# A change to a kernel

A Trainium2 kernel in raw Bass. Each change is traced through the code before it is run; then its result is given, and at the end why.

## The inputs

From the reference program:

~~~python
D_MODEL = 1024
BATCH = 1
SEQ = 256
DEPTH = 2
DEC_BATCH = 8
DEC_SEQ = 1
PAST_LEN = 1024
PAGE_SIZE = 128
N_ATTN_LAYERS = (DEPTH + 1) // 2
N_SSM_LAYERS = DEPTH // 2
RMS_EPS = 1e-6
MLA_HEADS = 16
QK_NOPE = 64
QK_ROPE = 32
V_DIM = 64
Q_RANK = 384
KV_RANK = 256
MLA_IN = Q_RANK + KV_RANK + QK_ROPE
ROPE_THETA = 10000.0
ATTN_SCALE = (QK_NOPE + QK_ROPE) ** -0.5
Q_BLOCK = 128
D_INNER = 2 * D_MODEL
SSM_HEAD_DIM = 64
SSM_HEADS = D_INNER // SSM_HEAD_DIM
SSM_GROUPS = 4
D_STATE = 128
CONV_W = 4
CONV_DIM = D_INNER + 2 * SSM_GROUPS * D_STATE
SSM_IN = D_INNER + CONV_DIM + SSM_HEADS
SSD_CHUNK = 128
DT_MIN = 0.001
DT_MAX = 0.1
D_FF = 2816
N_EXPERTS = 8
TOP_K = 2
D_FF_EXPERT = 2816
kernel_name = 'hybrid_mla_mamba2_moe_adaln_step'
F32 = jnp.float32
~~~

The reference program's inputs, by name, type and shape:

~~~text
x_prompt: float32 [1, 256, 1024]
x_sample: float32 [8, 1, 1024]
c_prompt: float32 [1, 1024]
c_sample: float32 [8, 1024]
cache_kv_latent: float32 [1, 80, 128, 256]
cache_k_rope: float32 [1, 80, 128, 32]
page_table: int32 [8, 8]
state_ssm: float32 [1, 8, 32, 64, 128]
state_conv: float32 [1, 8, 3, 3072]
w_ada: float32 [2, 1024, 6144]
b_ada: float32 [2, 6144]
norm_mix_g: float32 [2, 1024]
norm_ffn_g: float32 [2, 1024]
norm_final_g: float32 [1024]
mla_w_in: float32 [1, 1024, 672]
mla_q_norm_g: float32 [1, 384]
mla_kv_norm_g: float32 [1, 256]
mla_w_qb: float32 [1, 384, 1536]
mla_w_kvb: float32 [1, 256, 2048]
mla_w_o: float32 [1, 1024, 1024]
ssm_w_in: float32 [1, 1024, 5152]
ssm_conv_w: float32 [1, 4, 3072]
ssm_conv_b: float32 [1, 3072]
ssm_dt_bias: float32 [1, 32]
ssm_a_log: float32 [1, 32]
ssm_d: float32 [1, 32]
ssm_norm_g: float32 [1, 2048]
ssm_w_out: float32 [1, 2048, 1024]
ffn_w_gate: float32 [1, 1024, 2816]
ffn_w_up: float32 [1, 1024, 2816]
ffn_w_down: float32 [1, 2816, 1024]
moe_w_router: float32 [1, 1024, 8]
moe_w_gate: float32 [1, 8, 1024, 2816]
moe_w_up: float32 [1, 8, 1024, 2816]
moe_w_down: float32 [1, 8, 2816, 1024]
~~~

## The kernel

This version passes the check below. Parts that the changes do not touch are left out, as marked.

~~~python
from contextlib import ExitStack
import concourse.bass as bass
from concourse import mybir
F32 = mybir.dt.float32
I32 = mybir.dt.int32
ALU = mybir.AluOpType
ACT = mybir.ActivationFunctionType
AX = mybir.AxisListType.X
ds = bass.ds
P = 128
D = 1024
DC = D // P
TP = 256
NB = 8
T = TP + NB
TOKS = [(0, 128), (128, 128), (256, NB)]
EPS = 1e-6
H = 16
NOPE, ROPE, VD = 64, 32, 64
QK = NOPE + ROPE
QR, KVR = 384, 256
QC, KC = QR // P, KVR // P
SCALE = QK ** -0.5
PAST, PAGE = 1024, 128
NPG = PAST // PAGE
DI = 2048
IC = DI // P
SH, SP_, SG, SN = 32, 64, 4, 128
HG = SH // SG
# ... lines 30 to 33 left out
NE = 8
CAPH, CAPL = 128, 64
CAPS = CAPH + CAPL
ROUNDS = -(-T // CAPH)
NP = NE // 2
# ... lines 39 to 49 left out
    order = []
# ... lines 51 to 64 left out
    before = len(range(t % MS, MOE, NS)) if t % MS < NS else 0
# ... lines 66 to 68 left out
C_ID, C_ONE, C_U, C_UX, C_CAUSAL, C_IOTA = 0, 128, 256, 384, 512, 640
# ... lines 70 to 73 left out
C_SEL = C_TIE + NE
C_TOK = C_SEL + 9
C_ALL = C_TOK + 3
V_BADA, V_GMIX, V_GFFN = 0, 96, 112
# ... lines 78 to 83 stand in the diff
    return 16 * (n // NS + 1)
def ada1_pairs(h):
    return range(h * 12 // H, (h + 1) * 12 // H)
def build(nc, a, o):
    ctx = ExitStack()
    def sb(name, shape, dt=F32, c=None):
        return (c or ctx).enter_context(nc.sbuf_tensor(name, shape, dt))
    def sem(name):
        return ctx.enter_context(nc.semaphore(name))
    bank = [ctx.enter_context(nc.psum_tensor(f"bank{i}", [P, 512], F32)) for i in range(8)]
# ... lines 94 to 101 left out
    small = sb("small", [P, DC, NB])
    eps = sb("eps", [P, 2])
    ring = sb("ring", [P, NS, SLOT])
    ident = cst[:, C_ID:C_ID + P]
    ones = cst[:, C_ONE:C_ONE + P]
# ... lines 107 to 115 left out
    wkvb = sb("wkvb", [P, KC, 2 * D], c=c1)
    latcache = sb("latcache", [P, 4, NPG, KVR + ROPE], c=c1)
    wqb = latcache[:, 0:2, :, :].rearrange("p a b c -> p (a b c)")[:, 0:QC * H * QK].rearrange(
# ... lines 119 to 151 left out
    pages = sb("pages", [1, NB * NPG], I32, c=c1)
# ... lines 153 to 155 left out
    c2 = ExitStack()
    actT = sb("actT", [P, FC, T], c=c2)
# ... lines 158 to 163 stand in the diff
    convbuf = sb("convbuf", [P, 4 * (3 + T) + 2 * TP], c=c3)
    raw = convbuf[:, 0:4 * (3 + T)].rearrange("p (u t) -> p u t", u=4)
    acc = convbuf[:, 4 * (3 + T):].rearrange("p (u t) -> p u t", u=2)
    coff = convbuf[:, 0:8 * P].rearrange("p (u q t) -> p u q t", u=2, q=4)
    ecum = convbuf[:, 8 * P:12 * P].rearrange("p (q t) -> p q t", q=4)
    stT = sb("stT", [P, CVC, NB, 3], c=c3)
    usbuf = sb("usbuf", [P, CVC, 3 + 3 * NB], c=c3)
    usv = usbuf[:, :, :].rearrange("p c t -> p (c t)")
    tail = usv[:, 0:CVC * (3 + NB)].rearrange("p (c t) -> p c t", c=CVC)
    usy = usv[:, CVC * (3 + NB):CVC * (3 + 2 * NB)].rearrange("p (c t) -> p c t", c=CVC)
    ust = usv[:, CVC * (3 + 2 * NB):].rearrange("p (c t) -> p c t", c=CVC)
    btok = usv[:, 0:2 * P].rearrange("p (t n) -> p t n", t=2)
    cbT = usv[:, 2 * P:4 * P].rearrange("p (t n) -> p t n", t=2)
    dtbuf = sb("dtbuf", [P, 3, T], c=c3)
    dtw, dta, dtb = (dtbuf[:, i, :] for i in range(3))
    hin = dtbuf[:, :, :].rearrange("p i t -> p (i t)")[:, 0:512]
    dtT = sb("dtT", [P, T], c=c3)
# ... lines 181 to 187 stand in the diff
    segs = sb("segs", [P, 32 * P], c=c3)
# ... lines 189 to 195 stand in the diff
    st = sb("st", [P, 2, IC, SN], c=c3)
    wide = sb("wide", [P, 4 * T], c=c3)
    uout = wide[:, 0:8 * SN].rearrange("p (c n) -> p c n", c=8)
# ... lines 199 to 209 stand in the diff
    comb = sb("comb", [P, 3, NE], c=c4)
    slotix = sb("slotix", [P, 3, NE], c=c4)
    r1 = sb("r1", [P, 3], c=c4)
    r2 = sb("r2", [P, 3], c=c4)
    cnt = sb("cnt", [P, NE], c=c4)
# ... lines 215 to 238 left out
    yeH = sb("yeH", [P, D], c=c4)
    yeL = sb("yeL", [P, D], c=c4)
    ringx = sb("ringx", [P, MS - NS, SLOT], c=c4)
    hrow = nc.dram_tensor("hrow", [T, D], F32, kind="Internal").ap()
    hgrow = sb("hgrow", [P, 2, D], c=c4)
    rowix = [sb(f"rowix{i}", [P, 1], I32, c=c4) for i in range(2)]
# ... lines 245 to 258 stand in the diff
      heads_copied heads_turned lora_products lora_scalar lora_vector osamp_copied router_done start_in
      start_turned weights_ready zeroed""".split()
    s = {name: sem(name) for name in names}
    ring_ready = [sem(f"ring_ready{i}") for i in range(NS)]
# ... lines 263 to 269 stand in the diff
    wg0 = a["ffn_w_gate"][0].rearrange("(c p) n -> p c n", p=P)
    wu0 = a["ffn_w_up"][0].rearrange("(c p) n -> p c n", p=P)
# ... lines 272 to 299 left out
    def _(sp):
        def fill(slot, dst, src):
            sp.dma_start(dst, src).then_inc(ring_ready[slot], 16)
        def fill8(n, dst_cols, src, extra=0):
            sp.wait_ge(s["units"], extra * 2 + unit(n - NS))
            fill(n % NS, slot8(n)[:, 0:src.shape[1], 0:dst_cols], src)
        def ada(layer, base, first, last):
            for j in range(2 * (last - first)):
                n = base + j
                if n >= NS:
                    sp.wait_ge(s["units"], unit(n - NS))
                col = 512 * (first + j // 2)
                fill(n % NS, slot4(n), wada[layer, :, 4 * (j % 2):4 * (j % 2) + 4, col:col + 512])
        sp.dma_start(cn[0:1, :], a["c_prompt"]).then_inc(s["start_in"], 16)
        sp.dma_start(cn[1:9, :], a["c_sample"]).then_inc(s["start_in"], 16)
        sp.dma_start(cst[:], a["consts"]).then_inc(s["start_in"], 16)
        sp.dma_start(vn[0:96, 0, :], a["b_ada"].rearrange("l (r p) -> (l r) p", p=P)).then_inc(s["vecs_in"], 16)
        sp.dma_start(vn[96:112, 0, :], a["norm_mix_g"].rearrange("l (r p) -> (l r) p", p=P)).then_inc(s["vecs_in"], 16)
        sp.dma_start(vn[112:128, 0, :], a["norm_ffn_g"].rearrange("l (r p) -> (l r) p", p=P)).then_inc(s["vecs_in"], 16)
        sp.dma_start(vn[0:96, 1, :], a["ssm_conv_w"][0].rearrange("k (r p) -> (k r) p", p=P)).then_inc(s["vecs_in"], 16)
        sp.dma_start(vn[96:120, 1, :], a["ssm_conv_b"][0].rearrange("(r p) -> r p", p=P)).then_inc(s["vecs_in"], 16)
        sp.dma_start(vn[120:128, 1, :], a["norm_final_g"].rearrange("(r p) -> r p", p=P)).then_inc(s["vecs_in"], 16)
        sp.dma_start(vn[0:3, 2, :], a["mla_q_norm_g"][0].rearrange("(r p) -> r p", p=P)).then_inc(s["vecs_in"], 16)
        sp.dma_start(vn[3:5, 2, :], a["mla_kv_norm_g"][0].rearrange("(r p) -> r p", p=P)).then_inc(s["vecs_in"], 16)
        sp.dma_start(vn[5:21, 2, :], a["ssm_norm_g"][0].rearrange("(r p) -> r p", p=P)).then_inc(s["vecs_in"], 16)
        sp.dma_start(xn[:, 0:2, :], a["x_prompt"][0].rearrange("(c p) d -> p c d", p=P)).then_inc(s["x_in"], 16)
        sp.dma_start(xn[0:NB, 2, :], a["x_sample"].rearrange("b s d -> (b s) d")).then_inc(s["x_in"], 16)
        ada(0, ADA0, 0, 4)
        for j, w in enumerate((256, 256, 160)):
            fill8(IN0 + j, w, win0[:, :, 256 * j:256 * j + w])
        ada(0, ADAR, 4, 12)
# ... lines 331 to 337 stand in the diff
            load_pages(sp, b, lat_of(b), rope_of(b))
        sp.wait_ge(s["olat_group"], 2)
        with sp.Fori(0, 2) as i:
            for j in range(4):
                for w, src in enumerate((wg0, wu0)):
                    fill8(GU + 2 * j + w, 256, src[:, :, ds(i * 1024 + 256 * j, 256)], i * NS)
        for j in range(8, 11):
            for w, src in enumerate((wg0, wu0)):
# ... lines 346 to 355 left out
        for j in range(8):
            n = WOUT + j
            sp.wait_ge(s["units"], unit(n - NS))
            fill(n % NS, ring[:, n % NS, :].rearrange("p (c n) -> p c n", c=IC), wout_d[:, :, P * j:P * (j + 1)])
        sp.wait_ge(s["router_done"], 4)
        rounds = sp.value_load(rnd[0:1, 0:1], min_val=1, max_val=ROUNDS)
        with sp.Fori(0, rounds) as r:
            for p in range(NP):
                expert = {"heavy": sp.value_load(ids[0:1, p:p + 1], min_val=0, max_val=NE - 1),
                          "light": sp.value_load(ids[0:1, NP + p:NP + p + 1], min_val=0, max_val=NE - 1)}
                for tile in MOE_TILES[p * (MT // NP):(p + 1) * (MT // NP)]:
                    _, who, kind, g, i = tile
# ... lines 368 to 372 left out
                    else:
                        rows = SLOT // width
                        src = (mg if kind == "gate" else mu)[ds(e, 1), :, rows * i:rows * (i + 1), f0:f0 + width]
                    sp.wait_ge(s["moe_used"], r * MT + (t + 1))
                    sp.dma_start(moe_slot(t).rearrange("p (c n) -> p c n", c=rows),
                                 src.rearrange("a p c n -> (a p) c n")).then_inc(moe_ready[t % MS], 16)
    @block.gpsimd
# ... lines 380 to 395 stand in the diff
                g.wait_ge(s["ada_turned"], 24)
            if b == 0:
# ... lines 398 to 406 left out
                g.dma_start(o[5][0].rearrange("b s r -> (b s) r"), ltok[0:NB, 2, KVR:]).then_inc(s["out_done"], 16)
        g.wait_ge(s["out_done"], 64)
# ... lines 409 to 416 stand in the diff
            g.dma_start(st[:, b], sview[b]).then_inc(st_loaded[b], 16)
        g.dma_start(o[9][0][:, 0:2, :], a["state_conv"][0][:, 1:3, :]).then_inc(s["out_done"], 16)
# ... lines 419 to 437 stand in the diff
        g.wait_ge(s["rows_out"], 48)
        g.wait_ge(s["router_done"], 4)
# ... lines 440 to 449 left out
        for t in range(2):
            g.wait_ge(s["yout_scalar"], t + 1)
            g.wait_ge(s["rows_copied"], DC + 6 + t + 1)
            g.dma_start(o[0][0, t * P:(t + 1) * P, :], yout[:, t, :]).then_inc(s["out_done"], 16)
        g.wait_ge(s["yout_scalar"], 3)
        g.wait_ge(s["rows_copied"], DC + 9)
# ... lines 456 to 458 left out
    def _(pe):
        mm = pe.matmul
        def tile_ready(n, more=0):
            pe.wait_ge(ring_ready[n % NS], more + ready_value(n))
        def square_sum(k, c):
            pe.wait_ge(s["sq_ready"], k * DC + c + 1)
            mm(bank[SQUARES[k]][:, 0:T], ones, squares(k, c), start=c == 0, stop=c == DC - 1).then_inc(s["ss_ready"], 1)
# ... lines 466 to 492 left out
        def ada_turn(u, out, copied):
            pe.wait_ge(s["ada_copied"], copied)
            for q in range(4):
                m = mm(out[q], adaS[:, u, q * P:(q + 1) * P], cst[:, C_SEL:C_SEL + 9], start=True, stop=True)
            m.then_inc(s["ada_turned"], 1)
        for c in range(DC):
            square_sum(0, c)
        pe.wait_ge(s["cond_silu"], 1)
# ... lines 501 to 524 left out
        for b_, c_, n_ in ((6, QC, KC), (5, 0, QC)):
            for k in range(n_):
# ... lines 527 to 533 stand in the diff
            for k in range(KC):
# ... lines 535 to 538 left out
        for t, (t0, tn) in enumerate(TOKS):
# ... lines 540 to 634 left out
        for g_ in range(2):
# ... lines 636 to 762 left out
        for c in (DC - 2, DC - 1):
# ... lines 764 to 770 stand in the diff
                m = pe.transpose(bank[4 + n][:, 24 * c:24 * c + 24], stn[:, cc * P:(cc + 1) * P], ident[0:24, 0:24])
# ... lines 772 to 774 left out
        for k in range(DC):
            m = mm(bank[6][0:SH, 0:T], slot8(DTW)[:, k, 0:SH], hT[:, k, :], start=k == 0, stop=k == DC - 1)
# ... lines 777 to 798 left out
        pe.wait_ge(s["us_silu"], 1)
        for n in range(2):
            if n == 0:
                pe.wait_ge(s["tail_copied"], 6)
            for q in range(4):
                m = pe.transpose(bank[4 + n][0:NB, q * P:(q + 1) * P], bcT[:, 4 * n + q, TP:T], ident)
            m.then_inc(s["heads_turned"], 1)
        pe.wait_ge(s["weights_ready"], 2)
        W17 = 2 * NB + 1
        for h in range(SH):
            m = mm(bank[7][(h % 2) * 64:(h % 2) * 64 + 64, W17 * (h // 2):W17 * (h // 2 + 1)], ident[0:SH, h:h + 1].to_broadcast([SH, 64]),
                   exr[0:SH, :], start=True, stop=True)
        m.then_inc(s["heads_turned"], 1)
# ... lines 812 to 826 stand in the diff
                if t == 0 and g_ > 0:
                    pe.wait_ge(s["y_ready"], 2 * g_)
                for q in range(4):
# ... lines 830 to 836 stand in the diff
            for t in range(2):
                m = mm(bank[7][:, (2 + t) * P:(3 + t) * P], bcT[:, g_, t * P:(t + 1) * P], bcT[:, SG + g_, t * P:(t + 1) * P], start=True, stop=True)
# ... lines 839 to 853 left out
            mm(bank[7][:, :], btok[:, 0, :], xdt[:, 2, :], start=True, stop=True).then_inc(s["hin_done"], 1)
            pe.wait_ge(s["hin_copied"], g_ + 1)
# ... lines 856 to 859 left out
            m.then_inc(s["hlast_done"], 1)
            for half in range(2):
                pe.wait_ge(s["seg_ready"], 4 * g_ + 2 * half + 2)
                pe.wait_ge(s["coff_ready"], 2 * g_ + half + 1)
                b_ = bank[4 + half]
                for q in range(4):
# ... lines 866 to 869 left out
                    mm(b_[rows, c0_:c0_ + P], xdt[:, 0, x0], gseg[:, half, 0, q, :], start=True, stop=True, skip_group_check=True)
# ... lines 871 to 889 stand in the diff
                m = mm(bank[4 + t][0:tn, 0:NE], hT[:, k, t0:t0 + tn], wr[:, k, :], start=k == 0, stop=k == DC - 1)
# ... lines 891 to 893 left out
        for n in range(6):
            t, half = n // 2, n % 2
            tn = TOKS[t][1]
            if n >= 4:
                pe.wait_ge(s["rows_copied"], DC + n - 3)
# ... lines 899 to 901 left out
            m.then_inc(s["rows_turned"], 1)
# ... lines 903 to 913 left out
        pe.wait_ge(s["rows_copied"], DC + 6)
# ... lines 915 to 1043 left out
        for n in range(6):
# ... lines 1045 to 1052 left out
            m.then_inc(s["rows_turned"], 1)
    @block.scalar
    def _(act):
        f = act.activation
        def square(k, c):
            if k == 1 and c >= QC + KC:
                act.wait_ge(s["ss_ready"], k * DC + c - (QC + KC) + 1)
            f(squares(k, c), xT[:, c, :], ACT.Square).then_inc(s["sq_ready"], 1)
        def deviation(k):
            act.wait_ge(s["ss_ready"], (k + 1) * DC)
            f(rvar[:], bank[SQUARES[k]][:, 0:T], ACT.Sqrt, scale=1.0 / D, bias=eps[:, 0:1]).then_inc(s["std_ready"], 1)
        def shift_in(k, layer, shift):
            for c in range(DC):
                act.wait_ge(s["h_scaled"], k * (DC + 1) + c + 2)
                f(hT[:, c, 0:TP], hT[:, c, 0:TP], ACT.Identity, bias=mod[:, layer, shift * DC + c, 0:1]).then_inc(s["h_ready"], 1)
# ... lines 1068 to 1073 stand in the diff
                    act.wait_ge(s["rows_copied"], c + 1)
                square(k, c)
# ... lines 1076 to 1079 left out
        f(scT[:, :, 0:9], bank[4][:, 0:9 * DC].rearrange("p (c n) -> p c n", c=DC), ACT.Silu).then_inc(s["cond_silu"], 1)
        norm_act(0, 0, 0)
        for m in range(6):
            act.wait_ge(s["units"], unit(IN0 + m // 2, m % 2))
            if m < 5:
                f(projT[:, m, :], bank[m % 4][:, 0:T], ACT.Copy).then_inc(s["in0_copied"], 1)
            else:
                f(krT[64:96, 0, :], bank[m % 4][64:96, 0:T], ACT.Copy).then_inc(s["in0_copied"], 1)
        act.wait_ge(s["in0_copied"], 6)
        f(hT[:, 0:5, :], projT[:], ACT.Square).then_inc(s["lora_scalar"], 1)
        for i, (b_, width) in enumerate(((6, KVR), (5, QR))):
            act.wait_ge(s["lora_products"], 2 + i)
            f(hT[:, b_, :], bank[b_][:, 0:T], ACT.Sqrt, scale=1.0 / width, bias=eps[:, 0:1]).then_inc(s["lora_scalar"], 1)
        for n in range(4):
            act.wait_ge(s["v_done"], n + 1)
            f(vtok[:, n // 2, 512 * (n % 2):512 * (n % 2 + 1)], bank[n][:], ACT.Copy).then_inc(s["v_copied"], 1)
        for h in range(H):
            act.wait_ge(s["q_done"], h + 1)
            f(qT[0:QK, h, :], bank[h % 2][0:QK, 0:T], ACT.Copy).then_inc(s["q_copied"], 1)
            act.wait_ge(s["k_done"], h + 1)
            f(kT[0:NOPE, h, :], bank[2][64 * (h % 2):64 * (h % 2) + NOPE, 0:TP], ACT.Copy).then_inc(s["k_copied"], 1)
# ... lines 1101 to 1103 left out
            f(wkT[:, h % 2, :], bank[6][0:NOPE, 0:KVR], ACT.Copy).then_inc(s["wk_copied"], 1)
# ... lines 1105 to 1120 left out
        for g_ in range(2):
            for j in range(4):
# ... lines 1123 to 1128 left out
                for n in range(4):
                    c, half, i = n // 2, n % 2, 4 * b + n
                    act.wait_ge(s["lat_turned"], i + 1)
                    f(latT[:, b % 2, c, 512 * half:512 * (half + 1)], bank[4 + i % 2][:], ACT.Copy).then_inc(s["lat_copied"], 1)
# ... lines 1133 to 1137 left out
            f(sampP[:, PAST:PAST + NB], s8[:], ACT.Exp, bias=nm1[:], scale=SCALE, accum_out=ssum3[:, 2:3]).then_inc(s["samp_exp"], 1)
# ... lines 1139 to 1153 left out
        for c in range(CVC):
# ... lines 1155 to 1159 left out
            f(raw[:, c % 4, 3:3 + T], bank[c % 4][:, 0:T], ACT.Copy).then_inc(s["conv_copied"], 1)
# ... lines 1161 to 1163 left out
        def z_act(n0, n1):
            for n in range(n0, n1):
# ... lines 1166 to 1172 stand in the diff
        f(dtT[0:SH, :], dta[0:SH, :], ACT.Ln).then_inc(s["dt_scalar"], 1)
        z_act(0, 2)
        act.wait_ge(s["weights_ready"], 1)
        f(feat[0:SH, 2:5, :], feat[0:SH, 2:5, :], ACT.Exp).then_inc(s["feat_exp"], 1)
        z_act(2, 4)
        act.wait_ge(s["us_ready"], 1)
        f(xcT[:, :, TP:T], usy[:, 0:IC, :], ACT.Silu)
        f(bcT[:, :, TP:T], usy[:, IC:CVC, :], ACT.Silu).then_inc(s["us_silu"], 1)
        act.wait_ge(s["heads_copied"], 3)
        f(expd[:, :, NB:2 * NB], expd[:, :, NB:2 * NB], ACT.Exp).then_inc(s["us_silu"], 1)
        for g_ in range(SG):
            for n in range(4 * g_, 4 * g_ + 4):
# ... lines 1185 to 1188 left out
                if n % 2:
                    if n > 1:
                        act.wait_ge(s["coff_ready"], n // 2)
                    f(ecum, bank[6][:].rearrange("p (q t) -> p q t", q=4), ACT.Exp).then_inc(s["ecum_exp"], 1)
            act.wait_ge(s["hin_done"], g_ + 1)
            f(hin, bank[7][:], ACT.Copy).then_inc(s["hin_copied"], 1)
            act.wait_ge(s["hlast_done"], g_ + 1)
            if g_:
                act.wait_ge(s["hlast_out"], 16 * g_)
            f(hout, bank[7][:].rearrange("p (q n) -> p q n", q=4), ACT.Copy).then_inc(s["hlast_copied"], 1)
            act.wait_ge(s["hlast_copied"], g_ + 1)
            act.dma_start(o[6][0, 0, HG * g_:HG * (g_ + 1)].rearrange("(q j) p n -> (j p) q n", j=2), hout).then_inc(s["hlast_out"], 16)
            z_act(*Z_BEHIND[g_])
            act.wait_ge(s["zy_ready"], g_ + 1)
# ... lines 1203 to 1213 stand in the diff
        f(eps[:, 1:2], eps[:, 0:1], ACT.Exp)
        act.wait_ge(s["router_done"], 1)
        f(prob[:], rt[0][:], ACT.Exp).then_inc(s["rt_exp"], 1)
        for n in range(6):
            t, half = n // 2, n % 2
            tn = TOKS[t][1]
            act.wait_ge(s["rows_turned"], DC + n + 1)
            f(htok[0:tn, t, 512 * half:512 * (half + 1)], bank[n % 4][0:tn, :], ACT.Copy).then_inc(s["rows_copied"], 1)
        act.wait_ge(s["router_done"], 4)
        rounds = act.value_load(rnd[0:1, 0:1], min_val=1, max_val=ROUNDS)
        def gathered(n):
            for i in range(4):
                act.wait_ge(s["gathered"], n * 4 + (i + 1))
                f(hg[:, 2 * i:2 * i + 2, :], bank[i % 2][:, 0:2 * CAPS].rearrange("p (j t) -> p j t", j=2), ACT.Copy).then_inc(s["hg_ready"], 1)
        with act.Fori(0, rounds) as r:
            for p in range(NP):
# ... lines 1230 to 1232 left out
                for g, (_, width) in enumerate(GROUPS):
# ... lines 1234 to 1240 left out
                    f(turnH[:, 0:width // P, :], bank[3][:, 0:width].rearrange("p (q t) -> p q t", t=P), ACT.Copy).then_inc(s["moe_copied"], 1)
                act.wait_ge(s["moe_used"], r * MT + moe_done(p, "heavy", "down", NG - 1))
                for half in range(2):
                    f(yeH[:, 512 * half:512 * (half + 1)], bank[4 + half][:], ACT.Copy).then_inc(s["ye_ready"], 1)
                act.wait_ge(s["moe_used"], r * MT + moe_done(p, "light", "down", NG - 1))
                for half in range(2):
                    f(yeL[:, 512 * half:512 * (half + 1)], bank[6 + half][:], ACT.Copy).then_inc(s["ye_ready"], 1)
# ... lines 1248 to 1257 left out
    def _(v):
        steps = [0]
        def link(ins):
            steps[0] += 1
            ins.then_inc(s["dve_step"], 1)
            v.wait_ge(s["dve_step"], steps[0])
# ... lines 1264 to 1298 left out
        v.tensor_copy(vec[:], bank[5][:, 0:V_ALL]).then_inc(s["ada_copied"], 2)
        for c in range(DC):
            v.wait_ge(s["rows_turned"], c + 1)
            v.tensor_copy(xT[:, c, :], bank[c % 4][:, 0:T]).then_inc(s["rows_copied"], 1)
# ... lines 1303 to 1308 left out
            v.tensor_copy(adaS[:, q % 2, :], bank[4 + q % 2][:]).then_inc(s["ada_copied"], 1)
# ... lines 1310 to 1312 left out
        for i, (b_, c0_, c1_) in enumerate(((6, QC, QC + KC), (5, 0, QC))):
            v.wait_ge(s["lora_scalar"], 2 + i)
            link(v.reciprocal(hT[:, b_, :], hT[:, b_, :]))
            for c in range(c0_, c1_):
                ins = v.scalar_tensor_tensor(out=projT[:, c, :], in0=projT[:, c, :], scalar=vec[:, V_QG + c:V_QG + c + 1],
# ... lines 1318 to 1339 left out
                v.tensor_copy(adaS[:, (h // 2) % 2, :], bank[3][:]).then_inc(s["ada_copied"], 1)
# ... lines 1341 to 1365 left out
                v.tensor_copy(adaS[:, p % 2, :], bank[3 + 4 * (p % 2)][:]).then_inc(s["ada_copied"], 1)
# ... lines 1367 to 1374 left out
        for g_ in range(2):
# ... lines 1376 to 1393 left out
            for n in range(3):
                v.wait_ge(s["samp_pt_turned"], 3 * g_ + n + 1)
                if n < 2:
                    ins = v.tensor_copy(sampPT[:, 4 * n:4 * n + 4, :], bank[4 + n][:].rearrange("p (q t) -> p q t", q=4))
                else:
                    ins = v.tensor_copy(sampPT[0:NB, NPG, :], bank[6][0:NB, 0:P])
# ... lines 1400 to 1410 left out
        with v.Fori(0, FC // 2) as j:
            for q in range(2):
                v.wait_ge(s["gate_silu"], j * 2 + (q + 1))
                v.wait_ge(s["units"], j * 4 + unit(GU + 1, q))
                v.tensor_tensor(actT[:, ds(j * 2 + q, 1), :], sgate[:, q:q + 1, :], bank[2 + q][:, 0:T].unsqueeze(1), ALU.mult).then_inc(s["act_ready"], 1)
# ... lines 1416 to 1433 left out
            v.scalar_tensor_tensor(out=a_, in0=r_[:, 3:3 + TP], scalar=w[3], in1=a_, op0=ALU.mult, op1=ALU.add).then_inc(s["conv_summed"], 1)
        v.wait_ge(s["conv_summed"], CVC)
# ... lines 1436 to 1442 stand in the diff
        v.wait_ge(s["dt_scalar"], 1)
        v.tensor_scalar(A, B_, 1.0, None, ALU.add).then_inc(s["dt_vector"], 1)
# ... lines 1445 to 1461 left out
        v.tensor_scalar(feat[0:SH, 3, :], feat[0:SH, 2, :], e1, None, ALU.add).then_inc(s["weights_ready"], 1)
        v.tensor_copy(exr[0:SH, 0:NB], L[:, TP:T])
        v.tensor_copy(exr[0:SH, NB:2 * NB], X[:, TP:T])
        v.tensor_copy(exr[0:SH, 2 * NB:], hp_[0:SH, 2:3]).then_inc(s["weights_ready"], 1)
# ... lines 1466 to 1468 left out
        v.tensor_tensor(feat[0:SH, 4, :], feat[0:SH, 4, :], feat[0:SH, 1, :], ALU.mult).then_inc(s["weights_ready"], 1)
# ... lines 1470 to 1476 left out
            v.wait_ge(s["tail_turned"], n + 1)
            v.tensor_copy(cvtok[0:3 + NB, 512 * n:512 * (n + 1)], bank[4 + n % 2][0:3 + NB, :]).then_inc(s["tail_copied"], 1)
# ... lines 1479 to 1513 stand in the diff
            if hv == 0:
# ... lines 1515 to 1520 stand in the diff
            for t in range(2):
                v.wait_ge(s["xt_turned"], 2 * g_ + t + 1)
                src = bank[4 + t][:].rearrange("p (h x) -> p h x", h=HG)
                for slot, kind in (((0, 0), (2, 2), (3, 3)) if t == 0 else ((1, 1), (4, 4))):
                    ins = v.tensor_tensor(xdt[:, slot, :].rearrange("p (h x) -> p h x", h=HG), src,
                                          bc(wtok[:, kind, HG * g_:HG * (g_ + 1)], [P, HG, SP_]), ALU.mult)
            ins.then_inc(s["xdt_ready"], 1)
# ... lines 1528 to 1531 left out
            def seg(n):
# ... lines 1533 to 1536 left out
                for q in range(4):
                    hh = HG * g_ + 4 * half + q
                    ins = v.tensor_scalar(dseg[:, n % 2, q, :], bank[6][:, q * P:(q + 1) * P], wtok[:, 5 + t, hh:hh + 1], 0.0,
                                          ALU.subtract, ALU.min)
                ins.then_inc(s["seg_min"], 1)
            def weigh(n):
# ... lines 1543 to 1545 left out
                if t:
                    v.wait_ge(s["ecum_exp"], n // 2 + 1)
                    v.tensor_tensor(coff[:, half], ecum, mid(bcT[:, SG + g_, P:TP], 4), ALU.mult).then_inc(s["coff_ready"], 1)
# ... lines 1549 to 1564 stand in the diff
                    c = 4 * g_ + 2 * half + q
                    ins = v.scalar_tensor_tensor(out=xcT[:, c, 0:TP], in0=xcT[:, c, 0:TP], scalar=expd[:, c, 2 * NB:2 * NB + 1],
                                                 in1=bank[4 + half][:, q * TP:(q + 1) * TP], op0=ALU.mult, op1=ALU.add)
# ... lines 1568 to 1594 stand in the diff
        v.memset(sgL[:], 0.0).then_inc(s["moe_act"], 1)
# ... lines 1596 to 1600 left out
        for t, (_, tn) in enumerate(TOKS):
            ins = v.tensor_copy(rt[1][0:tn, t, :], bank[4 + t][0:tn, 0:NE])
# ... lines 1603 to 1617 left out
        link(v.scalar_tensor_tensor(out=rt[2][:], in0=rt[1][:], scalar=-2.0, in1=prob[:], op0=ALU.mult, op1=ALU.add))
# ... lines 1619 to 1629 left out
        link(v.scalar_tensor_tensor(out=keys[:], in0=bank[7][:, 3 * NE:4 * NE], scalar=float(NE), in1=cst[:, C_TIE:C_TIE + NE],
                                    op0=ALU.mult, op1=ALU.add))
# ... lines 1632 to 1646 left out
        for rows, t0, t1 in ((P, 0, 2), (NB, 2, 3)):
            ins = v.tensor_scalar(slotix[0:rows, t0:t1, :], slotix[0:rows, t0:t1, :], -1.0, None, ALU.add)
# ... lines 1649 to 1654 left out
        def picks(p):
            for t, (t0, tn) in enumerate(TOKS):
                v.tensor_scalar(pick[0:tn, t, 0:CAPH], iota[0:tn], slots[0:tn, t, p:p + 1], None, ALU.is_equal)
                ins = v.tensor_scalar(pick[0:tn, t, CAPH:CAPS], iota[0:tn, 0:CAPL], slots[0:tn, t, NP + p:NP + p + 1], None, ALU.is_equal)
            ins.then_inc(s["pick_ready"], 1)
        def weighted(p):
            for t, (t0, tn) in enumerate(TOKS):
                v.tensor_scalar(pickw[0:tn, t, 0:P], iota[0:tn], slots[0:tn, t, p:p + 1], combs[0:tn, t, p:p + 1], ALU.is_equal, ALU.mult)
                ins = v.tensor_scalar(pickw[0:tn, t, P:2 * P], iota2[0:tn], slots[0:tn, t, NP + p:NP + p + 1],
# ... lines 1664 to 1715 left out
            v.tensor_copy(yout[0:tn, t, 512:1024], bank[(3 + t) % 4][0:tn, :]).then_inc(s["rows_copied"], 1)
# ... lines 1717 to 1761 left out
~~~

## The check

Each version is built for the chip and then run in the instruction-level simulator with its race detector on. The run must end, and the outputs must be finite and agree with the reference within bounds. A version can fail by a data race, a semaphore race, a deadlock, NaN or inf, wrong values, a read of memory that it has not written, or a refusal by the build. The simulator fills memory that was never written with NaN and refuses most reads of bytes that still belong to an earlier tile.

## Change 1, to the kernel above

~~~diff
--- before.py
+++ after.py
@@ -78,6 +78,7 @@
 V_CW, V_CB, V_GFIN = 128, 224, 248
 V_QG, V_KVG, V_SNG = 256, 259, 261
 V_ALL = 277
+RENEW = [NB - 2, NB - 1] + list(range(NB - 2))
 def unit(n, q=1):
     return 2 * n + q + 1
 def ready_value(n):
@@ -158,6 +159,7 @@
     sgate = sb("sgate", [P, 2, T], c=c2)
     c2.close()
     c3 = ExitStack()
+    wr = sb("wr", [P, DC, NE], c=c3)
     xcT = sb("xcT", [P, IC, T], c=c3)
     bcT = sb("bcT", [P, 2 * SG, T], c=c3)
     sz = sb("sz", [P, IC, T], c=c3)
@@ -181,7 +183,8 @@
     dtA = sb("dtA", [P, T], c=c3)
     hp_ = sb("hp_", [P, 4], c=c3)
     feat = sb("feat", [P, 7, P], c=c3)
-    wtok = sb("wtok", [P, 7, SH], c=c3)
+    wtok = sb("wtok", [P, 8, SH], c=c3)
+    bcdot = wtok[:, 7, :].rearrange("p (g b) -> p g b", g=SG)
     exr = sb("exr", [P, 2 * NB + 1], c=c3)
     expd = sb("expd", [P, IC, 2 * NB + 1], c=c3)
     xdt = sb("xdt", [P, 5, 512], c=c3)
@@ -189,7 +192,6 @@
     dseg = segs[:, 0:8 * P].rearrange("p (u q t) -> p u q t", u=2, q=4)
     eseg = segs[:, 8 * P:16 * P].rearrange("p (u q t) -> p u q t", u=2, q=4)
     gseg = segs[:, 16 * P:32 * P].rearrange("p (u v q t) -> p u v q t", u=2, v=2, q=4)
-    outn = segs[:, 0:2 * T].rearrange("p (u t) -> p u t", u=2)
     cvtok = segs[0:3 + NB, 0:CVC * P]
     hout = stT[:, :, :, :].rearrange("p c b k -> p (c b k)")[:, 0:4 * P].rearrange("p (q n) -> p q n", q=4)
     bctok = sb("bctok", [NB, D], c=c3)
@@ -199,11 +201,17 @@
     ysT = sb("ysT", [P, IC, NB], c=c3)
     xds = sb("xds", [P, IC, NB], c=c3)
     stn = sz[:, :, :].rearrange("p c t -> p (c t)")[0:3 * NB, 0:CVC * P]
-    sqi = wide[:, :].rearrange("p (c t) -> p c t", c=4)
+    sqi = [z.rearrange("p (c t) -> p c t", c=4) for z in (wide[:, :], segs[:, 16 * P:16 * P + 4 * T])]
+    outn = segs[:, 16 * P + 4 * T:16 * P + 6 * T].rearrange("p (u t) -> p u t", u=2)
+    xbc = usv[:, 4 * P:5 * P].rearrange("p (c b) -> p c b", c=IC)
+    xflat = xcT[:, :, :].rearrange("p c t -> p (c t)")
+    renewed = [z.rearrange("p (c n) -> p c n", c=IC) for z in (xflat[:, 0:IC * SN], xflat[:, IC * SN:2 * IC * SN], segs[:, 0:IC * SN])]
+    brow = [xdt[:, i, :] for i in range(5)] + [convbuf[:, 512 * i:512 * (i + 1)] for i in range(3)]
+    bcd = nc.dram_tensor("bcd", [NB, D], F32, kind="Internal").ap()
     c3.close()
     c4 = ExitStack()
+    sb("wr_kept", [P, DC, NE], c=c4)
     htok = sb("htok", [P, 3, D], c=c4)
-    wr = sb("wr", [P, DC, NE], c=c4)
     prob = sb("prob", [P, 3, NE], c=c4)
     rt = [sb(f"rt{i}", [P, 3, NE], c=c4) for i in range(4)]
     msk = sb("msk", [P, 3, NE], c=c4)
@@ -245,14 +253,14 @@
     index_log = nc.dram_tensor("index_log", [ROUNDS * NP, 1], I32, kind="Internal").ap()
     yout = sb("yout", [P, 3, D], c=c4)
     c4.close()
-    names = """vecs_in x_in wmla_in pages_in ssm_in wr_in cond_silu rows_turned rows_copied ada_added ada_copied ada_turned x_ready
+    names = """vecs_in x_in pool_in cond_silu rows_turned rows_copied ada_added ada_copied ada_turned x_ready
       sq_ready ss_ready std_ready h_scaled h_ready x_final yout_scalar in0_copied ltok_turned ltok_copied v_done v_copied
       q_done q_copied k_done k_copied wk_turned wk_copied q_rotated q_ready qlat_done s_done s_maxed s_exp p_ready
       pt_turned pt_copied o_done o_copied lat_turned lat_copied rope_turned rope_copied samp_scored samp_maxed
       samp_exp samp_p_ready samp_pt_turned samp_pt_copied olat_group os_done wo_added gate_silu act_ready down_added
       stn_turned stn_copied conv_copied conv_summed conv_silu us_ready us_silu tail_turned tail_copied feat_exp
       xt_turned xdt_ready btok_copied cb_done cb_ready cum_spread seg_min seg_exp seg_ready ecum_exp
-      coff_ready hin_done hin_copied y_done y_ready hlast_done hlast_copied hlast_out bc_spread st_ready ys_ready
+      coff_ready hin_done hin_copied y_done y_ready hlast_done hlast_copied hlast_out c_spread rows_spread outer_ready st_ready ys_ready
       z_silu zy_ready gsq_ready gss_ready wout_added logit_done rt_exp rank_done pick_ready
       gathered index_done index_ready rows_out rows_gathered hg_ready back_turned back_ready ye_ready scat_done scat_added moe_used
       moe_silu moe_act moe_turned moe_copied out_done dve_step units dt_scalar dt_vector gated_vector gained
@@ -263,7 +271,7 @@
     moe_ready = ring_ready + [sem(f"moe_ready{i}") for i in range(NS, MS)]
     lat_ready = [sem(f"lat_ready{i}") for i in range(NB)]
     st_loaded = [sem(f"st_loaded{i}") for i in range(2)]
-    st_stored = [sem(f"st_stored{i}") for i in range(2)]
+    st_stored = [sem(f"st_stored{i}") for i in range(3)]
     wada = a["w_ada"].rearrange("l (c p) n -> l p c n", p=P)
     win0 = a["mla_w_in"][0].rearrange("(c p) n -> p c n", p=P)
     wo_d = a["mla_w_o"][0].rearrange("(c p) n -> p c n", p=P)
@@ -331,7 +339,7 @@
         ada(1, ADA1, 0, 12)
         for j in range(4):
             fill8(WO + j, 256, wo_d[:, :, 256 * j:256 * (j + 1)])
-        sp.wait_ge(s["pages_in"], 16)
+        sp.wait_ge(s["pool_in"], 16)
         sp.wait_ge(s["units"], unit(GU + 3 - NS))
         sp.wait_ge(s["ada_turned"], 24)
         for b in (4, 5):
@@ -380,16 +388,16 @@
     def _(g):
         g.memset(eps[:], EPS)
         g.memset(scT[:], 0.0).then_inc(s["zeroed"], 1)
-        g.dma_start(pages[:], a["page_table"].rearrange("b n -> (b n)").rearrange("(a n) -> a n", a=1)).then_inc(s["pages_in"], 16)
+        g.dma_start(pages[:], a["page_table"].rearrange("b n -> (b n)").rearrange("(a n) -> a n", a=1)).then_inc(s["pool_in"], 16)
         g.wait_ge(s["start_turned"], 1)
         g.wait_ge(s["start_turned"], 2)
         g.wait_ge(s["rows_turned"], DC)
         g.wait_ge(s["units"], unit(ADA0 + 7))
-        g.dma_start(wkvb[:], a["mla_w_kvb"][0].rearrange("(c p) n -> p c n", p=P)).then_inc(s["wmla_in"], 16)
-        g.dma_start(wqb, a["mla_w_qb"][0].rearrange("(c p) n -> p c n", p=P)).then_inc(s["wmla_in"], 16)
+        g.wait_ge(s["pool_in"], 16)
+        g.dma_start(wkvb[:], a["mla_w_kvb"][0].rearrange("(c p) n -> p c n", p=P)).then_inc(s["pool_in"], 16)
+        g.dma_start(wqb, a["mla_w_qb"][0].rearrange("(c p) n -> p c n", p=P)).then_inc(s["pool_in"], 16)
         g.memset(qpeT[0:ROPE, :, H:32], 0.0).then_inc(s["zeroed"], 1)
         g.memset(qlatT[:, :, :, H:32], 0.0).then_inc(s["zeroed"], 1)
-        g.wait_ge(s["pages_in"], 16)
         for b in (0, 1, 2, 3, 6, 7):
             if b == 6:
                 g.wait_ge(s["units"], unit(GU + 3 - NS))
@@ -409,8 +417,9 @@
         g.wait_ge(s["down_added"], DC)
         g.memset(raw[:, :, 0:3], 0.0).then_inc(s["zeroed"], 1)
         for i, name in enumerate(("ssm_dt_bias", "ssm_a_log", "ssm_d")):
-            g.dma_start(hp_[0:SH, i:i + 1], a[name][0].rearrange("(h a) -> h a", a=1)).then_inc(s["ssm_in"], 16)
-        g.dma_start(stn, a["state_conv"][0].rearrange("b k n -> (b k) n")).then_inc(s["ssm_in"], 16)
+            g.dma_start(hp_[0:SH, i:i + 1], a[name][0].rearrange("(h a) -> h a", a=1)).then_inc(s["pool_in"], 16)
+        g.dma_start(stn, a["state_conv"][0].rearrange("b k n -> (b k) n")).then_inc(s["pool_in"], 16)
+        g.dma_start(wr[:], a["moe_w_router"][0].rearrange("(c p) n -> p c n", p=P)).then_inc(s["pool_in"], 16)
         sview = a["state_ssm"][0].rearrange("b (c j) p n -> b (j p) c n", j=2)
         oview = o[8][0].rearrange("b (c j) p n -> b (j p) c n", j=2)
         for b in range(2):
@@ -419,19 +428,26 @@
         g.wait_ge(s["tail_copied"], 6)
         g.dma_start(o[7][0, 0], cvtok[0:3, :]).then_inc(s["out_done"], 16)
         g.dma_start(o[9][0][:, 2, :], cvtok[3:3 + NB, :]).then_inc(s["out_done"], 16)
-        for b in range(NB):
-            g.wait_ge(s["st_ready"], 2 * b + 2)
-            g.dma_start(oview[b], st[:, b % 2]).then_inc(st_stored[b % 2], 16)
-            if b + 2 < NB:
-                g.wait_ge(st_stored[b % 2], 16 * (b // 2 + 1))
-                g.wait_ge(s["ys_ready"], b + 1)
-                g.dma_start(st[:, b % 2], sview[b + 2]).then_inc(st_loaded[b % 2], 16)
-        g.wait_ge(st_stored[0], 64)
-        g.wait_ge(st_stored[1], 64)
+        g.wait_ge(s["heads_copied"], 2)
+        g.dma_start(bcd, bctok[:]).then_inc(s["rows_spread"], 16)
+        for b in range(2, NB):
+            g.wait_ge(s["ys_ready"], b - 1)
+            g.dma_start(st[:, b % 2], sview[b]).then_inc(st_loaded[b % 2], 16)
+        g.wait_ge(s["rows_spread"], 16)
+        g.wait_ge(s["y_done"], 2 * SG)
+        for i, b in enumerate(RENEW):
+            g.dma_start(brow[i], bcd[b:b + 1, 0:512].to_broadcast([P, 512])).then_inc(s["rows_spread"], 16)
+        for i, b in enumerate(RENEW):
+            g.wait_ge(s["st_ready"], i + 1)
+            g.dma_start(oview[b], renewed[(i + 2) % 3]).then_inc(st_stored[(i + 2) % 3], 16)
+            if i < NB - 2:
+                g.dma_start(st[:, i % 2], sview[i]).then_inc(st_loaded[i % 2], 16)
+        g.wait_ge(st_stored[0], 48)
+        g.wait_ge(st_stored[1], 32)
+        g.wait_ge(st_stored[2], 48)
         g.wait_ge(s["hlast_out"], 64)
         g.wait_ge(s["out_done"], 112)
         g.wait_ge(s["wout_added"], DC)
-        g.dma_start(wr[:], a["moe_w_router"][0].rearrange("(c p) n -> p c n", p=P)).then_inc(s["wr_in"], 16)
         for t, (t0, tn) in enumerate(TOKS):
             g.wait_ge(s["rows_copied"], DC + 2 * t + 2)
             g.dma_start(hrow[t0:t0 + tn, :], htok[0:tn, t, :]).then_inc(s["rows_out"], 16)
@@ -527,7 +543,7 @@
                 m = mm(bank[b_][:, 0:T], ones, hT[:, c_ + k, :], start=k == 0, stop=k == n_ - 1)
             m.then_inc(s["lora_products"], 1)
         pe.wait_ge(s["lora_vector"], 1)
-        pe.wait_ge(s["wmla_in"], 32)
+        pe.wait_ge(s["pool_in"], 48)
         wv = wkvb[:, :, :].rearrange("p c (h x) -> p c h x", h=H)
         for n in range(4):
             t, half = n // 2, n % 2
@@ -764,7 +780,7 @@
             square_sum(2, c)
         keep_clock(bank[6], 3)
         linear(XBC, CVC, DC, hT, "conv_copied", 0, 4, h_from=2 * DC)
-        pe.wait_ge(s["ssm_in"], 64)
+        pe.wait_ge(s["pool_in"], 128)
         for n in range(2):
             for c in range(12):
                 cc = 12 * n + c
@@ -812,15 +828,16 @@
         pe.wait_ge(s["weights_ready"], 3)
         for i in range(7):
             m = pe.transpose(bank[6][:, SH * i:SH * (i + 1)], feat[0:SH, i, :], ident[0:SH, 0:SH])
-        m.then_inc(s["heads_turned"], 1)
+        pe.wait_ge(s["weights_ready"], 4)
+        mm(bank[6][:, 7 * SH:8 * SH], ones, small[:, 0:SG, :].rearrange("p g b -> p (g b)"), start=True, stop=True).then_inc(s["heads_turned"], 1)
         pe.wait_ge(s["heads_copied"], 2)
         pe.wait_ge(s["heads_copied"], 4)
         def spread(b):
-            pe.wait_ge(s["ys_ready"], b) if b else pe.wait_ge(s["heads_copied"], 3)
-            for n in range(2):
-                m = mm(bank[2 + n][:, :], ident[0:NB, b:b + 1].to_broadcast([NB, P]), bctok[:, 512 * n:512 * (n + 1)], start=True, stop=True)
-            m.then_inc(s["bc_spread"], 1)
+            if b >= 2:
+                pe.wait_ge(s["ys_ready"], b - 1)
+            mm(bank[2 + b % 2][:, :], ident[0:NB, b:b + 1].to_broadcast([NB, P]), bctok[:, 512:1024], start=True, stop=True).then_inc(s["c_spread"], 1)
         spread(0)
+        spread(1)
         cumsp = 0
         for g_ in range(SG):
             for t in range(2):
@@ -830,7 +847,6 @@
                     m = pe.transpose(bank[4 + t][:, q * P:(q + 1) * P], xcT[:, 4 * g_ + q, t * P:(t + 1) * P], ident)
                 m.then_inc(s["xt_turned"], 1)
             if g_ > 0:
-                spread(2 * g_)
                 pe.wait_ge(s["hlast_copied"], g_)
             for t in range(2):
                 pe.transpose(bank[7][:, t * P:(t + 1) * P], bcT[:, g_, t * P:(t + 1) * P], ident)
@@ -871,19 +887,22 @@
                     mm(b_[rows, c0_ + P:c0_ + TP], xdt[:, 1, x0], gseg[:, half, 1, q, :], start=True, stop=False, skip_group_check=True)
                     m = mm(b_[rows, c0_ + P:c0_ + TP], hin[:, x0], coff[:, half, q, :], start=False, stop=True, skip_group_check=True)
                 m.then_inc(s["y_done"], 1)
-            spread(2 * g_ + 1)
+            if g_ < SG - 1:
+                spread(2 * g_ + 2)
             z_chunks(*Z_BEHIND[g_])
+            if g_ < SG - 1:
+                spread(2 * g_ + 3)
         pe.wait_ge(s["gated_vector"], 1)
         pe.wait_ge(s["gained"], SG)
         linear(WOUT, DC, IC, sz, "wout_added", 0, 2)
         for n in range(4):
             pe.wait_ge(s["gsq_ready"], n + 1)
             for k in range(4):
-                m = mm(bank[7][:, 0:T], ones, sqi[:, k, :], start=n == 0 and k == 0, stop=n == 3 and k == 3)
+                m = mm(bank[7][:, 0:T], ones, sqi[n % 2][:, k, :], start=n == 0 and k == 0, stop=n == 3 and k == 3)
             m.then_inc(s["gss_ready"], 1)
         linear(WOUT, DC, IC, sz, "wout_added", 2, norm=3, lag=2)
         keep_clock(bank[6], 3)
-        pe.wait_ge(s["wr_in"], 16)
+        pe.wait_ge(s["pool_in"], 128)
         for k in range(DC):
             pe.wait_ge(s["h_ready"], 3 * DC + k + 1)
             for t, (t0, tn) in enumerate(TOKS):
@@ -1068,6 +1087,8 @@
         def norm_act(k, layer, shift):
             f(eps[:, 1:2], eps[:, 0:1], ACT.Sqrt)
             for c in range(DC):
+                if k == 3 and c + 1 < NB:
+                    outer(c + 1)
                 if k:
                     act.wait_ge(s["x_ready"], (k - 1) * DC + c + 1)
                 else:
@@ -1166,7 +1187,7 @@
                 act.wait_ge(s["units"], unit(ZW + n // 2, n % 2))
                 f(sz[:, n, :], bank[n % 2][:, 0:T], ACT.Silu).then_inc(s["z_silu"], 1)
         act.wait_ge(s["dt_vector"], 1)
-        act.wait_ge(s["ssm_in"], 64)
+        act.wait_ge(s["pool_in"], 128)
         f(dtb[0:SH, :], dta[0:SH, :], ACT.Exp)
         f(hp_[0:SH, 3:4], hp_[0:SH, 1:2], ACT.Exp).then_inc(s["dt_scalar"], 1)
         act.wait_ge(s["dt_vector"], 2)
@@ -1203,11 +1224,24 @@
             for c in range(4 * g_, 4 * g_ + 4):
                 ins = f(sz[:, c, 0:TP], xcT[:, c, 0:TP], ACT.Copy, scale=vec[:, V_SNG + c:V_SNG + c + 1])
             ins.then_inc(s["gained"], 1)
+        def outer(i):
+            if i == 0:
+                act.wait_ge(s["rows_spread"], 16 + 16 * NB)
+            if i == 1:
+                act.wait_ge(s["gated_vector"], 1)
+            if i >= 3:
+                act.wait_ge(st_stored[(i + 2) % 3], 16 * (i // 3))
+            b = RENEW[i]
+            for c in range(IC):
+                ins = f(renewed[(i + 2) % 3][:, c, :], brow[i][:, SN * (c // 4):SN * (c // 4 + 1)], ACT.Copy, scale=xds[:, c, b:b + 1])
+            ins.then_inc(s["outer_ready"], 1)
+        act.wait_ge(s["zy_ready"], SG + 1)
         for n in range(4):
-            act.wait_ge(s["zy_ready"], SG + 1)
-            if n:
-                act.wait_ge(s["gss_ready"], n)
-            f(sqi, xcT[:, 4 * n:4 * n + 4, :], ACT.Square).then_inc(s["gsq_ready"], 1)
+            if n >= 2:
+                act.wait_ge(s["gss_ready"], n - 1)
+            f(sqi[n % 2], xcT[:, 4 * n:4 * n + 4, :], ACT.Square).then_inc(s["gsq_ready"], 1)
+            if n == 1:
+                outer(0)
         act.wait_ge(s["gss_ready"], 4)
         f(rvar[:], bank[7][:, 0:T], ACT.Sqrt, scale=1.0 / DI, bias=eps[:, 0:1]).then_inc(s["gsq_ready"], 1)
         norm_act(3, 1, 3)
@@ -1436,7 +1470,7 @@
         link(v.tensor_copy(small[:, 0, :], tail[:, 0, 3:]))
         W, A, B_, L, X = (z[0:SH, :] for z in (dtw, dta, dtb, dtT, dtA))
         v.wait_ge(s["units"], unit(DTW))
-        v.wait_ge(s["ssm_in"], 64)
+        v.wait_ge(s["pool_in"], 128)
         link(v.tensor_scalar(W, bank[6][0:SH, 0:T], hp_[0:SH, 0:1], None, ALU.add))
         link(v.tensor_scalar(A, W, -1.0, None, ALU.mult))
         v.tensor_tensor(A, A, W, ALU.min).then_inc(s["dt_vector"], 1)
@@ -1479,35 +1513,23 @@
         for n in range(2):
             v.wait_ge(s["heads_turned"], n + 1)
             v.tensor_copy(bctok[:, 512 * n:512 * (n + 1)], bank[4 + n][0:NB, :]).then_inc(s["heads_copied"], 1)
+        v.wait_ge(s["us_silu"], 1)
+        v.tensor_tensor(small[:, 0:SG, :], bcT[:, 0:SG, TP:T], bcT[:, SG:2 * SG, TP:T], ALU.mult).then_inc(s["weights_ready"], 1)
         v.wait_ge(s["heads_turned"], 3)
         v.tensor_copy(expd[:], bank[7][:, 0:IC * (2 * NB + 1)].rearrange("p (c n) -> p c n", c=IC)).then_inc(s["heads_copied"], 1)
         v.wait_ge(s["heads_turned"], 4)
-        v.tensor_copy(wtok[:], bank[6][:, 0:7 * SH].rearrange("p (i h) -> p i h", i=7)).then_inc(s["heads_copied"], 1)
+        v.tensor_copy(wtok[:], bank[6][:, 0:8 * SH].rearrange("p (i h) -> p i h", i=8)).then_inc(s["heads_copied"], 1)
         v.wait_ge(s["heads_copied"], 4)
-        v.wait_ge(s["us_silu"], 1)
         v.wait_ge(s["us_silu"], 2)
         link(v.tensor_tensor(xds[:], xcT[:, :, TP:T], expd[:, :, 0:NB], ALU.mult))
         v.wait_ge(s["conv_silu"], CVC)
         v.wait_ge(s["out_done"], 112)
-        def state_update(b, hv):
+        def state_output(b, hv):
             if hv == 0:
-                v.wait_ge(s["bc_spread"], b + 1)
+                v.wait_ge(s["c_spread"], b + 1)
                 v.wait_ge(st_loaded[b % 2], 16 * (b // 2 + 1))
-                if b:
-                    v.wait_ge(s["ys_ready"], b)
             shape = [P, 2, SG, SN]
-            b_row = bank[2][:].rearrange("p (g n) -> p g n", g=SG)[:, 2 * hv:2 * hv + 2, :].unsqueeze(2).to_broadcast(shape)
-            xb = xds[:, 8 * hv:8 * hv + 8, b].rearrange("p (g h) -> p g h", g=2).unsqueeze(3).to_broadcast(shape)
-            link(v.tensor_tensor(uout.rearrange("p (g h) n -> p g h n", g=2), b_row, xb, ALU.mult))
-            state = st[:, b % 2, 8 * hv:8 * hv + 8, :]
-            for c in range(8):
-                decay = expd[:, 8 * hv + c, NB + b:NB + b + 1]
-                ins = v.scalar_tensor_tensor(out=state[:, c, :], in0=state[:, c, :], scalar=decay, in1=uout[:, c, :], op0=ALU.mult, op1=ALU.add)
-            ins.then_inc(s["st_ready"], 1)
-        def state_output(b, hv):
-            v.wait_ge(s["st_ready"], 2 * b + hv + 1)
-            shape = [P, 2, SG, SN]
-            c_row = bank[3][:].rearrange("p (g n) -> p g n", g=SG)[:, 2 * hv:2 * hv + 2, :].unsqueeze(2).to_broadcast(shape)
+            c_row = bank[2 + b % 2][:].rearrange("p (g n) -> p g n", g=SG)[:, 2 * hv:2 * hv + 2, :].unsqueeze(2).to_broadcast(shape)
             state = st[:, b % 2, 8 * hv:8 * hv + 8, :].rearrange("p (g h) n -> p g h n", g=2)
             link(v.tensor_tensor(uout.rearrange("p (g h) n -> p g h n", g=2), state, c_row, ALU.mult))
             ins = v.tensor_reduce(ysT[:, 8 * hv:8 * hv + 8, b:b + 1], uout, AX, ALU.add)
@@ -1515,6 +1537,16 @@
                 link(ins)
             else:
                 ins.then_inc(s["ys_ready"], 1)
+                v.wait_ge(s["ys_ready"], b + 1)
+        def state_renew(i):
+            v.wait_ge(s["outer_ready"], i + 1)
+            if i >= 2:
+                v.wait_ge(st_loaded[i % 2], 16 * ((i + 6) // 2 + 1))
+            out = renewed[(i + 2) % 3]
+            for c in range(IC):
+                ins = v.scalar_tensor_tensor(out=out[:, c, :], in0=st[:, i % 2, c, :], scalar=expd[:, c, NB + RENEW[i]:NB + RENEW[i] + 1],
+                                             in1=out[:, c, :], op0=ALU.mult, op1=ALU.add)
+            ins.then_inc(s["st_ready"], 1)
         def group(g_):
             if g_:
                 v.wait_ge(s["y_done"], 2 * g_)
@@ -1549,16 +1581,15 @@
             n0 = 4 * g_
             seg(n0)
             seg(n0 + 1)
-            state_update(2 * g_, 0)
+            state_output(2 * g_, 0)
             weigh(n0)
             seg(n0 + 2)
-            state_output(2 * g_, 0)
             weigh(n0 + 1)
             seg(n0 + 3)
-            state_update(2 * g_, 1)
+            state_output(2 * g_, 1)
             weigh(n0 + 2)
             weigh(n0 + 3)
-            state_output(2 * g_, 1)
+            state_output(2 * g_ + 1, 0)
             for half in range(2):
                 v.wait_ge(s["y_done"], 2 * g_ + half + 1)
                 for q in range(2):
@@ -1568,27 +1599,36 @@
                 ins.then_inc(s["y_ready"], 1)
         for g_ in range(SG):
             group(g_)
-            for hv in range(2):
-                state_update(2 * g_ + 1, hv)
-                state_output(2 * g_ + 1, hv)
+            state_output(2 * g_ + 1, 1)
             v.wait_ge(s["y_ready"], 2 * g_ + 2)
             v.wait_ge(s["z_silu"], 4 * g_ + 4)
             v.tensor_tensor(xcT[:, 4 * g_:4 * g_ + 4, 0:TP], xcT[:, 4 * g_:4 * g_ + 4, 0:TP], sz[:, 4 * g_:4 * g_ + 4, 0:TP],
                             ALU.mult).then_inc(s["zy_ready"], 1)
         v.wait_ge(s["ys_ready"], NB)
+        v.tensor_tensor(xbc.rearrange("p (g q) b -> p g q b", g=SG), xds[:].rearrange("p (g q) b -> p g q b", g=SG),
+                        bcdot.unsqueeze(2).to_broadcast([P, SG, 4, NB]), ALU.mult)
+        link(v.tensor_tensor(ysT[:], ysT[:], expd[:, :, NB:2 * NB], ALU.mult))
         link(v.tensor_tensor(xcT[:, :, TP:T], xcT[:, :, TP:T], bc(expd[:, :, 2 * NB], [P, IC, NB]), ALU.mult))
+        link(v.tensor_tensor(ysT[:], ysT[:], xbc, ALU.add))
         link(v.tensor_tensor(xcT[:, :, TP:T], xcT[:, :, TP:T], ysT[:], ALU.add))
         v.tensor_tensor(xcT[:, :, TP:T], xcT[:, :, TP:T], sz[:, :, TP:T], ALU.mult).then_inc(s["zy_ready"], 1)
         v.wait_ge(s["zy_ready"], SG + 1)
         v.tensor_tensor(sz[:, :, TP:T], xcT[:, :, TP:T], bc(vec[:, V_SNG:V_SNG + IC], [P, IC, NB]), ALU.mult).then_inc(s["gated_vector"], 1)
+        state_renew(0)
         v.wait_ge(s["gss_ready"], 4)
         v.wait_ge(s["gsq_ready"], 5)
         link(v.reciprocal(rstd[:], rvar[:]))
         for c in range(DC):
+            if c + 1 < DC:
+                state_renew(c + 1)
             v.wait_ge(s["units"], unit(WOUT + c))
             link(v.tensor_tensor(outn[:, c % 2, :], bank[c % 4][:, 0:T], rstd[:], ALU.mult))
             residual(c, outn[:, c % 2, :], 1, 2, "wout_added")
         norm(3, 1, 3, 4, V_GFFN + DC)
+        v.wait_ge(st_stored[0], 48)
+        v.wait_ge(st_stored[1], 32)
+        v.wait_ge(st_stored[2], 48)
+        v.wait_ge(s["hlast_out"], 64)
         v.memset(turnH[:, 0, 0:NB], 0.0).then_inc(s["scat_added"], 1)
         v.memset(turnH[:, 1, 0:NB], 0.0).then_inc(s["x_final"], DC)
         v.memset(sgH[:], 0.0).then_inc(s["moe_act"], 1)
~~~

### Trace

1. Diff, in order.
- `RENEW` = [6,7,0,1,2,3,4,5].
- `wr` moves to the base of c3, and `wr_kept` holds its place in c4.
- `wtok` grows to 8 rows; `bcdot` views row 7.
- `outn` moves. `sqi` becomes two buffers. `xbc`, `renewed` (3), `brow` (8) and DRAM `bcd` are new.
- `pool_in` replaces four DMA semaphores. `c_spread`, `rows_spread`, `outer_ready` and a third `st_stored` appear.
- Pool: spreads B rows through DRAM, loads states, stores renewed ones.
- PE: one more matmul into bank 6; `spread` writes only C, alternating banks 2 and 3.
- ACT: `outer(i)` and double-buffered squares.
- DVE: `state_output` on old states, `state_renew`, a corrected sum, and the end waits.

2. `pool_in`. Pool issues pages (16) and waits for 16 before two weight loads (48). Could SP's wait for 16 be met by another load? No: both later loads are issued behind Pool's wait. The next five (three `hp_`, `stn`, `wr`) follow `down_added`, which depends on PE having passed its wait for 48. 48+80=128, the value all consumers use. Each wait needs every load issued up to it, so partial DMA counts cannot satisfy it early.

3. `wr` at the c3 base. Its 256 bytes lie where c2 may hold `actT`; the load follows `g.wait_ge(s["down_added"], DC)`, after the down products. In c4, `wr_kept` takes the same first 256 bytes, so the DMA's bytes survive, and `htok` starts behind them. Later c4 offsets are unchanged because `wr` leaves its old place. c3 grows by 256+128 bytes.

4. Index bounds. `segs` has 4096 words: `renewed[2]` 0:2048, `sqi[1]` 2048:3104, `outn` 3104:3632. `usv` has 648 words and `xbc` is 512:640, clear of `btok` and `cbT` (0:512). `xcT` has 4224 words, the two renewed views take 4096. `convbuf` has 1580, three brows take 1536.

5. Algebra. The new state is decay·S + x⊗B, so C·new = decay·(C·S) + x·(B·C). PE multiplies `ones` by `small[:, 0:SG, :]`, 32 columns of B·C, into bank 6 columns 224:256; `wtok` copies 8·32=256. `bcdot` as (g b) broadcast over q=4 chunks matches 16 chunks in 4 groups. `ysT` is multiplied by `expd[:, :, NB:2*NB]`, then `xbc` is added, with a link between. `xbc` is issued before the linked `ysT` product on the same strict-FIFO DVE queue, and that later instruction's completion is awaited.

6. Can `weights_ready` 4 deadlock? DVE increments it after `heads_turned` 2 and `us_silu` 1, before waiting for `heads_turned` 3. PE has issued turns 1, 2 and 3 before waiting for 4. The fourth head turn is now on the last matmul. Its start flag clears bits of bank 6 but not transposed data, as the Trainium skill's PSUM page says, and nothing there accumulates. DVE waits for `heads_turned` 4, so `small` is free after that.

7. `spread`. b=0,1 fill banks 2 and 3 after `heads_copied` 4. b=2 waits `ys_ready` 1: `state_output(0,1)` has finished with bank 2. b=3 waits 2 and b=7 waits 6. In group 0 PE issues both `y_done` increments, then spread(2), z chunks, spread(3). DVE reaches output(1,1) needing only `y_done` 2, and that precedes its `z_silu` wait; z chunks precede spread(3). Group 1 needs `c_spread` 3 and 4, both supplied. The last spreads are 6 and 7 at g_=2. No cycle.

8. State loads. b=2 waits `ys_ready` 1 and overwrites slot 0 after output 0; b=7 waits 6. Slot counts reach 64 each. Output `hv==1` also waits for its own `ys_ready`, so `uout` is not overwritten while read.

9. Brow. `bcd` is written after `heads_copied` 2 and its 16 is awaited before it is read. Could the brow loads overwrite `xdt`, `coff` or `ecum` in use? `y_done` 8 is PE's last read of them, and matmuls complete in order per the skill's TensorE page; DVE's `coff` work precedes it. `rows_spread` ends at 16+128=144, exactly `outer(0)`'s wait. Columns 0:512 of `bctok` are B.

10. Renewal indices. Stored slot (i+2)%3 gives 2,0,1,2,0,1,2,0: totals 48 for slot 0, 32 for slot 1, 48 for slot 2, matching the waits. `outer(3)` waits slot 2 at 16; `outer(7)` waits slot 0 at 32, the stores of i=1 and 4. Reload at i puts `sview[i]` in slot i%2, used by renew(i+2), whose `RENEW` value is i. Renew(2) waits 16·5=80: four old loads plus one. Renew(7) waits 16·7: four plus i=1,3,5. Reload follows `st_ready` i+1, after the last read. `renew(0)` and `renew(1)` use 6 and 7, already awaited by their outputs.

11. Is `xcT` still read when `outer(1)` writes `renewed[0]`? ACT is past all squares with `gss_ready` 4, and `gated_vector` closes DVE's last read. `outer(0)` writes `segs` 0:2048 after `zy_ready` 5, behind all seg work; `sqi[1]` likewise follows PE's `gseg` reads through `y_done` 8. Square n=2 waits gss 1, n=3 waits gss 2, so each `sqi` is free.

12. ACT and DVE interleave: ACT does outer(c+1) before needing x_ready of c; DVE does renew(c+1) before residual c. Renew(1) needs outer(1), which needs only `gated_vector`, issued before. Outer(3) needs store 0, which needs renew(0). At c=6 outer(7) needs store 4. No circle appears.

13. The old `wr_in` wait also kept c4 writers behind Pool's stores. What replaces it? DVE waits for all three `st_stored` and `hlast_out` before its c4 memsets; ACT writes `prob` and `htok` only after `router_done` 1, from DVE later. SP's MoE loads wait for `router_done` 4. `out_done` 112 was awaited by DVE earlier.

14. Operands: `ACT.Copy` with a [P,1] scale, DVE with SBUF/PSUM tensors, and Pool has no PSUM operand. Semaphore names: five removed, five added.

15. The lines of `squares`, `norm` and `residual` are left out. The riskiest new access is c4 data over `renewed`; the `st_stored` waits on DVE and `router_done` on ACT close it. The forecast is a pass.

Verdict before the run: it passes the check (chance of passing: 84 in 100).

### Result

The version passed the check. It also gave the right result on a Trainium2 chip.

## Why change 1 passed

A near version failed with a data race:

~~~text
RaceCondition: Single-core race (core 0)
WRITE(ringx) without proper synchronization with prior op READ(stT) that updates hlast_out to 64, but this WRITE only waited on hlast_out >= 48. Both are SDMA packets (numbered per (queue, engine) ring, over the whole run, in the order their producers registered them): prior is packets on HWDGE queue of Activation (qActDynamicHW) engines 0,1,2,3,4,5,6,7,8,9,10,11,12,13,14,15 (#3 on engine 0); current is packets on HWDGE queue of SP (qSPDynamicHW) engines 0,1,2,3,4,5,6,7,8,9,10,11,12,13,14,15 (#176 on engine 0): different DMA queues, and nothing but a waited semaphore orders packets across queu [cut]
[cut]
~~~

From that version to this one:

~~~diff
--- before.py
+++ after.py
@@ -1629,4 +1629,5 @@
         v.wait_ge(st_stored[1], 32)
         v.wait_ge(st_stored[2], 48)
+        v.wait_ge(s["hlast_out"], 64)
         v.memset(turnH[:, 0, 0:NB], 0.0).then_inc(s["scat_added"], 1)
         v.memset(turnH[:, 1, 0:NB], 0.0).then_inc(s["x_final"], DC)
~~~

The weak place is the reuse of c3 memory by c4. `hout` is a view of `stT`, and ACT's DMAs read it out, each adding 16 to `hlast_out`. ACT itself waits only for `16 * g_`, at most 48, so the fourth store is covered by no ACT wait.

Before this change, Pool waited for `hlast_out` 64 and then loaded `wr` with `wr_in`. PE waited for `wr_in` before the router matmuls, so everything behind them was ordered after that store. The change moves the load forward onto `pool_in`, and that chain is gone. Pool still waits for 64, but the later engines no longer wait for Pool at that point.

DVE's added `v.wait_ge(s["hlast_out"], 64)` replaces it. SP's MoE loads wait for `router_done` 4, whose producer lines are left out; it likely carries DVE's wait to SP.

The near version lacks only this line. Its message names SP's write of `ringx` against ACT's DMA read of `stT`: the write "only waited on hlast_out >= 48", and 64 was needed. The message also states the rule: "nothing but a waited semaphore orders packets" on different DMA queues. The DMA skill page agrees that the completion semaphore is the only order. The three `st_stored` waits guard the stores of `renewed` in the same way. The near version on the chip: not run.

The trace in hindsight. The forecast was right. Step 13 decided it: it asked what replaces the removed `wr_in` wait and named `hlast_out` beside the three `st_stored` waits, the very line the near version lacks. Step 15 put the riskiest access over `renewed`, while the near run's race lay over `stT`; step 13 covered both. Steps 3 and 13 rested on left-out producers of `down_added` and `router_done`, and step 15 named the unprinted helpers. The simulator pass settles those orders for the simulator, and the chip run shows a right result there.

To carry over. When a load that later engines waited for is moved earlier, list every DMA completion its old place also ordered, and check that each wait, at its full count, still reaches the first writer that reuses those bytes.
